# A change to a kernel

A Trainium2 kernel in raw Bass. Each change is traced through the code before it is run; then its result is given, and at the end why.

## The inputs

From the reference program:

~~~python
D_MODEL = 1024
BATCH = 1
SEQ = 256
DEPTH = 1
DEC_BATCH = 8
DEC_SEQ = 1
PAST_LEN = 1024
PAGE_SIZE = 128
R_HEADS = 4
R_DK = 128
R_DV = 256
R_CHUNK = 128
A_HEADS = 8
A_DH = 128
MOBA_BLOCK = 256
MOBA_TOPK = 3
Q_CHUNK = 64
ROPE_THETA = 10000.0
N_GROUPS = 4
EXPERTS_PER_GROUP = 8
N_EXPERTS = N_GROUPS * EXPERTS_PER_GROUP
D_EXPERT = 256
TOP_K_INNER = 2
EPS = 1e-6
R_QK_W = R_HEADS * R_DK
R_V_W = R_HEADS * R_DV
A_W = A_HEADS * A_DH
D_IN = 2 * R_QK_W + 2 * R_V_W + 3 * A_W + 2 * D_MODEL
kernel_name = 'retention_moba_hier_moe_step'
_drawn_inputs = setup_inputs
def setup_inputs(seed: int = 0) -> dict:
    key = jax.random.key(seed)
    ks = jax.random.split(key, 20)
    n_pages = PAST_LEN // PAGE_SIZE
    n_used = DEC_BATCH * n_pages
    n_pool = (n_used * 5 + 3) // 4
    perm = jax.random.permutation(ks[0], n_pool)
    page_table = perm[:n_used].reshape(DEC_BATCH, n_pages).astype(jnp.int32)
    f32 = jnp.float32
    nrm = lambda k, shape, s: jax.random.normal(k, shape, f32) * s
    return {
        'x_prompt': nrm(ks[1], (BATCH, SEQ, D_MODEL), 1.0),
        'x_sample': nrm(ks[2], (DEC_BATCH, DEC_SEQ, D_MODEL), 1.0),
        'cache_k': nrm(ks[3], (DEPTH, n_pool, PAGE_SIZE, A_HEADS, A_DH), 1.0),
        'cache_v': nrm(ks[4], (DEPTH, n_pool, PAGE_SIZE, A_HEADS, A_DH), 1.0),
        'state_ret': nrm(ks[5], (DEPTH, DEC_BATCH, R_HEADS, R_DK, R_DV), 0.1),
        'page_table': page_table,
        'norm_mix': 1.0 + nrm(ks[6], (DEPTH, D_MODEL), 0.02),
        'w_in': nrm(ks[7], (DEPTH, D_MODEL, D_IN), D_MODEL ** -0.5),
        'w_ret_o': nrm(ks[8], (DEPTH, R_V_W, D_MODEL), R_V_W ** -0.5),
        'w_att_o': nrm(ks[9], (DEPTH, A_W, D_MODEL), A_W ** -0.5),
        'w_o': nrm(ks[10], (DEPTH, D_MODEL, D_MODEL), D_MODEL ** -0.5),
        'norm_ffn': 1.0 + nrm(ks[11], (DEPTH, D_MODEL), 0.02),
        'w_router_group': nrm(ks[12], (DEPTH, D_MODEL, N_GROUPS), D_MODEL ** -0.5),
        'b_router_group': nrm(ks[13], (DEPTH, N_GROUPS), 0.01),
        'w_router_expert': nrm(ks[14], (DEPTH, D_MODEL, N_GROUPS, EXPERTS_PER_GROUP), D_MODEL ** -0.5),
        'b_router_expert': nrm(ks[15], (DEPTH, N_GROUPS, EXPERTS_PER_GROUP), 0.01),
        'w_gate': nrm(ks[16], (DEPTH, N_EXPERTS, D_MODEL, D_EXPERT), D_MODEL ** -0.5),
        'w_up': nrm(ks[17], (DEPTH, N_EXPERTS, D_MODEL, D_EXPERT), D_MODEL ** -0.5),
        'w_down': nrm(ks[18], (DEPTH, N_EXPERTS, D_EXPERT, D_MODEL), D_EXPERT ** -0.5),
        'norm_final': 1.0 + nrm(ks[19], (D_MODEL,), 0.02),
    }
def setup_inputs(seed=0):
    import zlib
    import numpy as np
    out = dict(_drawn_inputs(seed))
    spreads = {}
    factors = {'b_router_group': 8.0, 'b_router_expert': 5.99, 'norm_final': 2.826}
    for name, (base, spread) in spreads.items():
        noise = np.random.default_rng([zlib.crc32(name.encode()), seed]).standard_normal(out[name].shape)
        drawn = base * np.exp(spread * noise) if base else spread * noise
        out[name] = __import__('jax').numpy.asarray(drawn.astype(out[name].dtype))
    for name, factor in factors.items():
        out[name] = (out[name] * factor).astype(out[name].dtype)
    return out
~~~

## The kernel

This version passes the check below. Parts that the changes do not touch are left out, as marked.

~~~python
from contextlib import ExitStack
import numpy as np
import concourse.bass as bass
from concourse import mybir
from concourse.alu_op_type import AluOpType as ALU
ACT = mybir.ActivationFunctionType
AX = mybir.AxisListType
F32 = mybir.dt.float32
I32 = mybir.dt.int32
P = 128
DM = 1024
KT = DM // P
S = 256
NB = 8
T = S + NB
RH, RDV = 4, 256
AH, DH = 8, 128
# ... lines 18 to 20 left out
G, EPG = 4, 8
NE = G * EPG
DE = 256
FB = DE // P
CAP = 32
# ... lines 26 to 32 stand in the diff
BIG = 1.0e30
NOWHERE = 4096
SETS = 7
EPS = 1e-6
TOPK = 3
ROWS = (P, P, NB)
_WIDTHS = [("ident", P), ("ones", P), ("upper", P), ("causal", 3 * P), ("rmask", RH * P), ("rdec", RH * P),
           ("kdec", RH), ("rope", 2 * T), ("diag", NB * NB), ("own", AH), ("spread", NB * AH), ("edge", EDGES), ("slot", CAP),
           ("order", NE), ("val", 6), ("tile", XT), ("before", 16), ("after", 16)]
# ... lines 42 to 46 left out
def shape_constants():
# ... lines 48 to 71 left out
    put("tile", np.tile(np.arange(XT), (P, 1)))
# ... lines 73 to 75 left out
    put("before", np.tile((m < n).reshape(1, -1), (P, 1)))
    put("after", np.tile((m > n).reshape(1, -1), (P, 1)))
    put("spread", np.repeat(np.eye(NB), AH, 1), NB)
    return c
LD = [float(np.log(1.0 - 2.0 ** (-5.0 - h))) for h in range(RH)]
RING = 6
# ... lines 82 to 84 left out
N_O = DM // UC
# ... lines 86 to 97 left out
AT = {u: i for i, u in enumerate(UNITS)}
# ... lines 99 to 125 left out
def build(nc, x_prompt, x_sample, cache_k, cache_v, state_ret, page_table, norm_mix, w_in, w_ret_o, w_att_o,
# ... lines 127 to 129 left out
    with ctx:
# ... lines 131 to 134 left out
        def sem(name):
# ... lines 136 to 140 left out
        ring = [ring_all[:, i, :] for i in range(RING)]
# ... lines 142 to 144 left out
        gain = sb("gain", [P, DM])
# ... lines 146 to 149 left out
        xs = sb("xs", [P, 3, DM])
# ... lines 151 to 153 left out
        zdec_all = sb("zdec", [P, 4096])
# ... lines 155 to 172 left out
        st = sb("st", [P, 16])
# ... lines 174 to 217 left out
        down_of = lambda e: last_down if e == NE - 1 else down_w[e % SETS]
        xgT = [gain[:, 512 * i:512 * (i + 1)] for i in range(2)]
# ... lines 220 to 223 left out
        h2n = (gain, rows_a, rows_b)
        fbuf = [ring[i][:, 0:DM] for i in range(4)]
        fsam, fsq = ring[4][0:NB, 0:DM], ring[4][0:NB, DM:2 * DM]
        qrow, krow = zdec[:, 0:DM], zdec[:, DM:2 * DM]
# ... lines 228 to 230 left out
        texp_i = sb("texp_i", [1, XT + 1], I32)
# ... lines 232 to 248 left out
        onA, onB, xB = small(P, 6, CAP), small(P, 6, NE), small(P, 6, XT)
        xA = onA
        posE, wE, xBw, selx = small(P, 3, NE), small(P, 3, NE), small(P, 6, XT), prod
        dest, wrap, xbase = small(P, NT), small(P, NT), small(P, NE)
        xcnt, xtmp, xcnt_b = small(NE, 1), small(NE, 1), small(NE, P)
        xcum, xt2, xexp = small(1, NE), small(1, NE), small(1, XT + 1)
        assert r_at[0] <= 2048
        zps = [pb(f"zps{i}", [P, 512]) for i in range(2)]
        nps = [pb(f"nps{i}", [P, 512]) for i in range(2)]
        bps = pb("bps", [P, 1024])
        mps = pb("mps", [P, 1024])
        accs = [bps, mps]
# ... lines 261 to 264 left out
        (s_x, s_const, s_tab, s_router_in) = map(sem, ("x_in", "const_in", "page_table_in", "router_in"))
        s_ident, s_gT, s_wre, h_sq, h_rs, h_row = map(sem, ("ident_in", "gain_column_in", "router_expert_in", "h_square", "h_rsqrt", "h_root_row"))
        slot_in = [sem(f"slot_in{i}") for i in range(RING)]
        v_soon_in = [sem(f"v_soon_in{i}") for i in range(V_SOON)]
        k_in = [sem(f"k_in{i}") for i in range(KRING)]
        v_used, page_done, dve, acts = map(sem, ("v_used", "page_done", "dve_chain", "act_chain"))
        h_ready, hT_ps, hT_done = map(sem, ("h_ready", "hT_ps", "hT_done"))
        z_ready, zt_done, n_ready, n_done = map(sem, ("z_ready", "zt_done", "n_ready", "n_done"))
        z_free = [sem(f"z_free{i}") for i in range(2)]
        rope_done, pchain = map(sem, ("rope_done", "pool_chain"))
        q_out, v_out = map(sem, ("q_rows_out", "v_rows_out"))
        qb_in = [sem(f"qb_in{i}") for i in range(2)]
        vb_in = [[sem(f"vb_in{i}{c}") for c in range(2)] for i in range(2)]
        out_done = sem("out_done")
        a_S, a_P, a_PT, a_PTc, a_O, a_Oc, a_mx, a_ex = map(sem, (
            "a_S", "a_P", "a_PT", "a_PTc", "a_O", "a_Oc", "a_mx", "a_ex"))
        r_B, r_Bc, r_Bs, r_qd, r_C, r_fin, r_N, r_X, r_Xc, r_silu, r_st = map(sem, (
            "r_B", "r_Bc", "r_Bs", "r_qd", "r_C", "r_fin", "r_N", "r_X", "r_Xc", "r_silu", "r_st"))
        r_root = sem("r_root")
        d_S, d_O, d_mul, d_N, d_X, d_Xc, d_qm = map(sem, (
            "d_S", "d_O", "d_mul", "d_N", "d_X", "d_Xc", "d_qm"))
        st_in = [sem(f"st_in{i}") for i in range(3)]
        st_out = [sem(f"st_out{i}") for i in range(3)]
        f_S, f_mx, f_ex, f_P, f_PT, f_PTc, f_att, f_new, f_nT = map(sem, (
            "f_S", "f_mx", "f_ex", "f_P", "f_PT", "f_PTc", "f_att", "f_new", "f_nT"))
        m_done, h2_out, pw_zero, f_vo, f_own = map(sem, ("m_done", "h2_out", "pw_zero", "f_vo", "f_own"))
        x_T, x_Tc, y_T, wr_done, l_T, l_Tc, t_log, h2_root = map(sem, (
            "x_T", "x_T_copied", "y_T", "router_scaled", "logits_T", "logits_T_copied", "t_log", "h2_root"))
        y_sq, t_oh, t_pos, t_lhs, t_idx, t_e2 = map(sem, (
            "y_square", "t_oh", "t_pos", "t_lhs", "t_idx", "t_e2"))
        t_exp, t_tabs = map(sem, (
            "t_exp", "t_tabs"))
        x_in2 = [sem(f"xg_in{i}") for i in range(2)]
        e_T, e_Tc, e_GU, e_sg, e_ac, e_H, e_Hc, e_D, e_Dc = map(sem, (
            "e_T", "e_Tc", "e_GU", "e_sg", "e_ac", "e_H", "e_Hc", "e_D", "e_Dc"))
        e_pick, e_pickT, e_pickTc, e_S, e_Sc, e_C = map(sem, ("e_pick", "e_pickT", "e_pickTc", "e_S", "e_Sc", "e_C"))
        gu_in = [sem(f"gate_up_in{i}") for i in range(SETS)]
        d_in = [sem(f"down_in{i}") for i in range(SETS)]
# ... lines 303 to 309 stand in the diff
            for t in range(2):
                sp.dma_start(xs[:, t, :], x_prompt[0, P * t:P * (t + 1), :]).then_inc(s_x, 16)
            sp.dma_start(xs[0:NB, 2, :], x_sample.rearrange("b s d -> (b s) d")).then_inc(s_x, 16)
            sp.dma_start(ptab[:, :], page_table.rearrange("b n -> (b n)").rearrange("(o n) -> o n", o=1)).then_inc(s_tab, 16)
            def slot_free(n):
# ... lines 315 to 324 left out
            def col_unit(n, w, c, inner):
                src = w.rearrange("(p k) c -> p k c", k=KT) if inner else w.rearrange("(k p) c -> p k c", p=P)
                unit(n, ring[n % RING][:, :].rearrange("p (k c) -> p k c", k=KT), src[:, :, c:c + UC])
# ... lines 328 to 342 left out
            def value_pages(j, out, signal):
                for k in range(2):
                    pid = sp.value_load(ptab[0:1, 2 * j + k:2 * j + k + 1], min_val=0, max_val=NPOOL - 1)
                    sp.dma_start(out[:, DM * k:DM * (k + 1)],
                                 cache_v[0, bass.ds(pid, 1)].rearrange("o s h d -> (o s) (h d)")).then_inc(signal, 16)
            for n, (kind, j) in enumerate(UNITS):
# ... lines 349 to 352 left out
                elif kind == "v":
                    slot_free(n)
                    value_pages(j, ring[n % RING], slot_in[n % RING])
# ... lines 356 to 369 left out
            def gate_up_in(b, e):
                for a, w in enumerate((w_gate, w_up)):
# ... lines 372 to 404 left out
            def next_down(e):
                sp.wait_ge(e_D, 2 * ((e - SETS) // 4 + 1))
                down_in(e % SETS, e)
            downs = SETS
            for e in range(SETS, NE):
                sp.wait_ge(e_GU, e + 1 - SETS)
# ... lines 411 to 416 left out
            sp.wait_ge(e_D, 2 * ((NE - 2 - SETS) // 4 + 1))
            sp.wait_ge(residual_read, 1)
            for half, signals in enumerate((d_in, None)):
                for e in range(NE - 4, NE):
                    sp.dma_start(down_of(e).rearrange("p (f n) -> p f n", f=FB)[:, :, 512 * half:512 * (half + 1)],
                                 w_down[0, bass.ds(e, 1), :, 512 * half:512 * (half + 1)].rearrange("o (f p) n -> p (o f) n", p=P)
                                 ).then_inc(signals[e % SETS] if signals else d_last, 16)
            sp.wait_ge(t_exp, 1)
            extra = sp.value_load(texp_i[0:1, XT:XT + 1], min_val=0, max_val=XT)
            with sp.If(extra > 0):
                with sp.Fori(0, XT // 2) as j:
                    for a in range(2):
# ... lines 429 to 431 left out
                        sp.wait_ge(e_D, j * 4 + (2 * NQUAD + 2 * a))
                        down_in(a, ex)
                sp.wait_ge(e_GU, NE + XT)
            sp.wait_ge(e_GU, NE)
            sp.dma_start(gain[:, :], norm_final.rearrange("(o d) -> o d", o=1).partition_broadcast(P)
                         .rearrange("p o d -> p (o d)")).then_inc(fgain, 16)
            for n, t in enumerate((0, 1)):
                sp.wait_ge(o_x[t], 1)
                sp.dma_start(y_prompt[0, P * t:P * (t + 1), :], fbuf[2 + t]).then_inc(o_w, 16)
            sp.wait_ge(o_w, 48)
        @block.gpsimd
        def _(pool):
            link_n = [0]
            def link(ins):
                link_n[0] += 1
                ins.then_inc(pchain, 1)
                pool.wait_ge(pchain, link_n[0])
# ... lines 449 to 455 left out
            for lo, hi in ((0, 584), (648, DM)):
# ... lines 457 to 487 left out
            pool.dma_start(v_rows, dret[:, DM:2 * DM]).then_inc(v_out, 16)
# ... lines 489 to 510 left out
            for p in range(NPAIR):
# ... lines 512 to 515 left out
            pool.wait_ge(t_exp, 1)
            extra = pool.value_load(texp_i[0:1, XT:XT + 1], min_val=0, max_val=XT)
            pool.wait_ge(t_idx, 2)
            with pool.If(extra > 0):
                with pool.Fori(0, XT) as j:
                    pool.wait_ge(e_T, j + NPAIR)
                    pool.tensor_copy(tcol[:, 0:1], tidx_i[:, bass.ds(j + NE, 1)]).then_inc(pchain, 1)
                    pool.wait_ge(pchain, j + (base + 1))
                    pool.sem_inc(past_wait, 1)
                    gather(0, xg[0][0:CAP, :], tcol[0:CAP, 0:1])
# ... lines 526 to 535 stand in the diff
        @block.scalar
        def _(act):
            act.dma_start(gT[:, :], norm_mix.rearrange("o (p k) -> p (o k)", k=KT)).then_inc(s_gT, 16)
            act.dma_start(cst[:, 0:2 * P], consts[:, 0:2 * P]).then_inc(s_ident, 16)
            act.dma_start(cst[:, 2 * P:CW], consts[:, 2 * P:CW]).then_inc(s_const, 16)
            def load_x():
                for t in range(2):
                    act.dma_start(xs[:, t, :], x_prompt[0, P * t:P * (t + 1), :]).then_inc(s_x, 16)
                act.dma_start(xs[0:NB, 2, :], x_sample.rearrange("b s d -> (b s) d")).then_inc(s_x, 16)
            chain = [0]
            def link(ins):
                chain[0] += 1
                ins.then_inc(acts, 1)
                act.wait_ge(acts, chain[0])
# ... lines 550 to 552 left out
            act.activation(qb[0][:, :], xs[:, 1, :], ACT.Square, accum_out=st[:, 13:14]).then_inc(h_sq, 1)
            act.wait_ge(s_gT, 16)
            for k in range(KT):
                act.wait_ge(hT_ps, k + 1)
                act.activation(hT[:, k, :], (zps + nps)[k % 4][:, 0:T], ACT.Copy, scale=gT[:, k:k + 1]).then_inc(hT_done, 1)
# ... lines 558 to 562 left out
            def rows_of(j, q):
                act.wait_ge(n_ready, j + 1)
                ps = nps[j % 2][:, 0:384].rearrange("p (t d) -> p t d", t=3)
# ... lines 566 to 568 left out
                elif q < 24:
                    copy(zatt[:, :, c:c + P], ps[:, 0:2, :]).then_inc(n_done, 1)
                    copy(zdec[0:NB, c:c + P], ps[0:NB, 2, :]).then_inc(n_done, 1)
                elif q < 32:
                    a, r = COL["kdec"][0], q - 28
                    for t in range(2):
                        act.activation(kdd[:, t, r, :], ps[:, t, :], ACT.Copy, scale=cst[:, a + r:a + r + 1]).then_inc(n_done, 1)
# ... lines 576 to 581 left out
            def own_copy(m):
# ... lines 583 to 587 left out
                z, ps = zt[m % 2], zps[m % 2]
                if m in ROTATED:
                    scale = DH ** -0.5 if m < 8 or 24 <= m < 28 else 1.0
                    act.activation(z[:, :], ps[:, 0:T], ACT.Copy, scale=scale)
                    act.activation(zs[m % 2][0:64, :], ps[64:128, 0:T], ACT.Copy, scale=scale)
                    act.activation(zs[m % 2][64:128, :], ps[0:64, 0:T], ACT.Copy, scale=scale).then_inc(zt_done, 1)
# ... lines 594 to 597 left out
            def next_weights(n):
                src = w_in[0].rearrange("(p k) c -> p k c", k=KT)[:, :, in_column(n):in_column(n) + UC]
                act.dma_start(ring[n % RING][:, :].rearrange("p (k c) -> p k c", k=KT), src).then_inc(slot_in[n % RING], 16)
            def attention(s):
# ... lines 602 to 608 left out
                if k == 1:
                    if h < AH:
                        act.wait_ge(a_mx, h + 1)
                        for t, (lo, hi) in enumerate(((0, 128), (128, 384))):
                            act.activation(sm[:, lo:hi], sm[:, lo:hi], ACT.Exp, bias=st[:, t:t + 1],
                                           accum_out=st[:, 2 + t:3 + t]).then_inc(a_ex, 1)
# ... lines 615 to 617 left out
            def retention(m):
                for r in range(RH):
# ... lines 620 to 626 left out
                    if k == 5:
                        act.wait_ge(r_root, r + 1)
                        for t in range(2):
                            act.activation(zret[:, t, 2048 + RDV * r:2048 + RDV * (r + 1)], lo[:, 256 * t:256 * (t + 1)],
                                           ACT.Identity, bias=gst[:, r % 2, 22 + t:23 + t],
                                           scale=gst[:, r % 2, 18 + t:19 + t]).then_inc(r_N, 1)
                        act.wait_ge(r_fin, r + 1)
                        act.dma_start(ret_prompt[0, 0, r], sfin[r]).then_inc(r_st, 16)
            for m in range(2 * N_IN):
# ... lines 636 to 642 left out
                elif m < 48:
                    copy(retT[:, m - 40, :], zps[m % 2][:, 0:T]).then_inc(zt_done, 1)
                else:
                    act.activation(sigT[:, m - 48, :], zps[m % 2][:, 0:T], ACT.Sigmoid).then_inc(z_free[m % 2], 1)
# ... lines 647 to 654 left out
                if m + 1 in SAMPLE_AT:
                    b = SAMPLE_AT.index(m + 1)
                    act.wait_ge(st_in[b % 3], 16 * (b // 3 + 1))
                    for h in range(RH):
                        act.activation(stt[b % 3][:, h, :], stt[b % 3][:, h, :], ACT.Copy,
                                       scale=float(np.exp(LD[h]))).then_inc(d_mul, 1)
            act.wait_ge(f_mx, 1)
            act.activation(sc64, sc64, ACT.Exp, bias=sm64[:, 2:3], accum_out=sm64[:, 3:4]).then_inc(f_ex, 1)
# ... lines 663 to 671 left out
            for k in range(KT):
                act.wait_ge(x_T, k + 1)
                copy(xT[:, k, :], zps[k % 2][:, 0:T]).then_inc(x_Tc, 1)
            act.wait_ge(r_st, 16 * RH)
            act.wait_ge(v_used, N_V)
            copy(vo, nps[0][:, :]).then_inc(f_vo, 1)
            for k in range(8):
# ... lines 679 to 683 left out
                copy(zt[m % 2][:, :], zps[m % 2][:, 0:T]).then_inc(zt_done, 1)
                if k == 6:
                    act.wait_ge(n_done, 2 * (N_ROWS + 6))
                    for t in (0, 2):
                        act.activation(h2n[t][0:ROWS[t], 0:768], xs[0:ROWS[t], t, 0:768], ACT.Square,
                                       accum_out=st[0:ROWS[t], 6 + t:7 + t]).then_inc(y_sq, 1)
# ... lines 690 to 692 left out
            for t, r in enumerate(ROWS):
                link(act.activation(h2n[t][0:r, :], xs[0:r, t, :], ACT.Copy, scale=st[0:r, 9 + t:10 + t]))
# ... lines 695 to 697 left out
            def silu(par, n):
                act.wait_ge(e_GU, n)
                act.activation(hid[par], nps[par][:, 0:64], ACT.Silu).then_inc(e_sg, 1)
            def h_copy(par, q, i, n, used):
# ... lines 702 to 704 left out
                copy(acT[q % 2][:, 64 * i:64 * (i + 1)], nps[par][:, 256:256 + FB * CAP]).then_inc(e_Hc, 1)
            def y_copy(bank, rows, half, n):
                act.wait_ge(e_D, n)
                copy(ysb[rows, 512 * half:512 * (half + 1)], bank[rows, :]).then_inc(e_Dc, 1)
            def pick_copy(q, rows, n):
                act.wait_ge(e_pickT, n)
# ... lines 711 to 723 stand in the diff
                with act.Fori(0, XT) as j:
                    silu(0, j + (NE + 1))
                    h_copy(0, 0, 0, j + (NE + 1), None)
                    pick_copy(0, CAP, j + (NQUAD + 1))
                    for half in range(2):
                        y_copy(zps[1], slice(0, CAP), half, j * 2 + (2 * NQUAD + half + 1))
# ... lines 730 to 745 stand in the diff
        @block.tensor
        def _(pe):
            pe.wait_ge(s_ident, 16)
            def tr(out, in_, rows):
                return pe.transpose(out, in_, ident[0:rows, 0:rows])
            def all_tiles(ps, src, k):
                for t, r in enumerate(ROWS):
                    mm = tr(ps[:, P * t:P * t + r], src[0:r, t, k:DM:KT], r)
                return mm
            pe.wait_ge(s_x, 48)
            for k in range(KT):
                if k >= 4:
                    pe.wait_ge(hT_done, k - 3)
                all_tiles((zps + nps)[k % 4], xs, k).then_inc(hT_ps, 1)
            pe.wait_ge(h_rs, 1)
            for t, r in enumerate(ROWS):
                mm = pe.matmul(bps[:, P * t:P * t + r], st[0:r, 9 + t:10 + t].to_broadcast([r, P]), ident[0:r, 0:r],
# ... lines 763 to 766 left out
            def features(n, fb, m, rhs):
                if fb == 0:
                    pe.wait_ge(slot_in[n % RING], slot_value(n))
                w = ring[n % RING][:, :].rearrange("p (k c) -> p k c", k=KT)
                for k in range(KT):
                    if m == 0:
                        pe.wait_ge(h_ready, k + 1)
                    mm = pe.matmul(zps[m % 2][:, 0:T], w[:, k, P * fb:P * (fb + 1)], rhs[:, k, :],
                                   start=(k == 0), stop=(k == KT - 1))
                mm.then_inc(z_ready, 1)
            def rows_out(j):
                if j >= 2:
                    pe.wait_ge(n_done, 2 * (j - 1))
                return [nps[j % 2][:, P * t:P * (t + 1)] for t in range(3)]
# ... lines 781 to 796 left out
            def last_rows(k):
                pe.wait_ge(zt_done, 48 + k + 1)
                out = rows_out(N_ROWS + k)
                for t, r in enumerate(ROWS):
# ... lines 801 to 1007 left out
            def tile_rows():
                pe.wait_ge(t_lhs, 4)
                row_table(bps[:, 768:768 + XT], xA, xB)
            def x_tr(par, x_value, copied, picked, rows):
                if copied is not None:
                    pe.wait_ge(e_Tc, copied)
# ... lines 1014 to 1017 left out
                for k in range(KT):
                    at = slice(2 * CAP * par, 2 * CAP * par + rows)
                    mm = pe.transpose(zps[0][:, 2 * CAP * k:2 * CAP * k + rows], xg[par][0:rows, k:DM:KT], ident[at, at])
                mm.then_inc(e_T, 1)
            def gate_up(par, x, b, x_copied, landed):
                pe.wait_ge(e_Tc, x_copied)
                pe.wait_ge(gu_in[b], landed)
                w = gate_up_w[b].rearrange("p a (k f) -> p a k f", k=KT)
                for k in range(KT):
                    for q in range(TILES):
                        f = P * (q % 2) + 64 * (q // 2)
                        mm = pe.matmul(nps[par][CAP * q:CAP * (q + 1), 0:P].rearrange("p (a f) -> p a f", a=2),
# ... lines 1030 to 1032 left out
            def h_tr(par, n):
                pe.wait_ge(e_ac, n)
                pe.sem_inc(past_wait, 1)
                for h in range(2):
                    at = slice(64 * h, 64 * (h + 1))
                    mm = pe.matmul(nps[par][at, 256:256 + 64], hid[par][at, :], ident[at, at], start=True, stop=True,
                                   tile_position=(64 * h, 64 * h))
                mm.then_inc(e_H, 1)
            def down(bank, q, experts, half, h_copied):
                pe.wait_ge(e_Hc, h_copied)
                for b, landed, _ in experts:
                    pe.wait_ge(d_in[b], landed)
                pe.sem_inc(past_wait, 1)
                for f in range(FB):
                    for i, (_, _, w) in enumerate(experts):
                        mm = pe.matmul(bank[CAP * i:CAP * (i + 1), 0:512], acT[q % 2][:, 64 * i + CAP * f:64 * i + CAP * (f + 1)],
                                       w.rearrange("p (f n) -> p f n", f=FB)[:, f, 512 * half:512 * (half + 1)],
                                       start=(f == 0), stop=(f == FB - 1), tile_position=(0, CAP * i), skip_group_check=True)
                mm.then_inc(e_D, 1)
            def pick_turn(q, rows, n, x_copied):
                pe.wait_ge(e_pick, n)
                pe.wait_ge(e_Tc, x_copied)
                pe.sem_inc(past_wait, 1)
                for t, r in enumerate(ROWS):
                    mm = tr(zps[0][0:rows, P * t:P * t + r], pick[q % 2][0:r, t, 0:rows], r)
                mm.then_inc(e_pickT, 1)
            def add_rows(t, q, half, rows):
                return pe.matmul(accs[t][:, 512 * half:512 * (half + 1)], pickT[q % 2][0:rows, P * t:P * (t + 1)],
                                 ysb[0:rows, 512 * half:512 * (half + 1)], start=False, stop=True, skip_group_check=True)
            def sample_rows(bank, q, half, rows):
                pe.matmul(bank[0:NB, :], pickT[q % 2][0:rows, S:T], ysb[0:rows, 512 * half:512 * (half + 1)],
                          start=True, stop=True).then_inc(e_S, 1)
            y_n, s_n = [0], [0]
            def quad_half(q, half):
                pe.wait_ge(e_pickTc, q + 1)
                pe.wait_ge(e_Dc, 2 * q + half + 1)
                for t in range(2):
                    add_rows(t, q, half, P)
                pe.wait_ge(e_Dc, y_n[0])
                if s_n[0]:
                    pe.wait_ge(e_Sc, s_n[0])
                sample_rows(zps[1], q, half, P)
                s_n[0] += 1
            def residual_in():
                pe.wait_ge(t_idx, 2)
                for t in range(2):
                    for half in range(2):
                        mm = pe.matmul(accs[t][:, 512 * half:512 * (half + 1)], ident, xs[:, t, 512 * half:512 * (half + 1)],
                                  start=True, stop=True, skip_group_check=True)
                mm.then_inc(residual_read, 1)
            def pair_x(p):
                x_tr(p % 2, 16 * (p // 2 + 1), p if p >= 1 else None, (p - 1) // 2 if p >= 3 else None, 2 * CAP)
            def expert_gate_up(e):
# ... lines 1086 to 1098 stand in the diff
            pair_x(0)
            for e in range(NE):
# ... lines 1101 to 1109 stand in the diff
                    if at == e:
                        quad_half(q, half)
                if e == 2:
                    tile_base()
                if e == 4:
                    tile_rows()
                if e == 7:
                    residual_in()
            q = NQUAD - 1
            quad_down(q, 0)
# ... lines 1120 to 1127 stand in the diff
            add_rows(0, q, 1, P).then_inc(e_C, 1)
            add_rows(1, q, 1, P).then_inc(e_C, 1)
            pe.wait_ge(t_exp, 1)
            extra = pe.value_load(texp_i[0:1, XT:XT + 1], min_val=0, max_val=XT)
            with pe.If(extra > 0):
                with pe.Fori(0, XT // 2) as j:
                    for a in range(2):
                        x_tr(0, j * 32 + 16 * (a + NPAIR // 2 + 1), j * 2 + (a + NPAIR), j * 2 + (a + NQUAD), CAP)
                        gate_up(0, xgT[0], a, j * 2 + (a + NPAIR + 1), j * 32 + 32 * (-(-NE // SETS) + 1))
                        h_tr(0, j * 2 + (a + NE + 1))
                        pick_turn(0, CAP, j * 2 + (a + NQUAD + 1), j * 2 + (a + NPAIR + 1))
                        pe.wait_ge(e_Sc, j * 4 + (2 * a + 2 * NQUAD))
                        for half in range(2):
                            if half:
                                pe.wait_ge(e_Dc, j * 4 + (2 * a + 2 * NQUAD + 1))
                            down(zps[1], 0, [(a, j * 16 + 16 * (-(-NE // SETS) + 1), down_w[a])], half, j * 2 + (a + NE + 1))
                        pe.wait_ge(e_pickTc, j * 2 + (a + NQUAD + 1))
                        pe.wait_ge(e_Dc, j * 4 + (2 * a + 2 * NQUAD + 2))
                        pe.sem_inc(past_wait, 1)
                        for half in range(2):
                            for t in range(2):
                                mm = add_rows(t, 0, half, CAP)
                            if half:
                                mm.then_inc(e_C, 1)
                            sample_rows((zps, nps)[half][1], 0, half, CAP)
        @block.vector
        def _(v):
            chain = [0]
            def link(ins):
                chain[0] += 1
                ins.then_inc(dve, 1)
                v.wait_ge(dve, chain[0])
# ... lines 1160 to 1171 left out
            link(v.memset(st[:, 14:15], 1.0))
            v.wait_ge(s_x, 48)
            link(v.tensor_tensor_reduce(junkx[:, :], xs[:, 0, :], xs[:, 0, :], 1.0, 0.0, ALU.mult, ALU.add, st[:, 12:13]))
            link(v.tensor_tensor_reduce(junkx[0:NB, :], xs[0:NB, 2, :], xs[0:NB, 2, :], 1.0, 0.0, ALU.mult, ALU.add,
                                        st[0:NB, 14:15]))
            v.wait_ge(h_sq, 1)
            hx, hy, ht = st[:, 12:15], st[:, 9:12], st[:, 6:9]
            link(v.tensor_scalar(hx, hx, 1.0 / DM, EPS, ALU.mult, ALU.add))
# ... lines 1180 to 1197 left out
            def a_max(h):
# ... lines 1199 to 1202 left out
                v.tensor_reduce(st[:, 0:1], sm[:, 0:128], AX.X, ALU.max, negate=True)
                link(v.tensor_reduce(st[:, 1:2], sm[:, 128:384], AX.X, ALU.max, negate=True))
                v.sem_inc(a_mx, 1)
            def a_scale(h):
                v.wait_ge(a_ex, 2 * (h + 1))
                link(v.reciprocal(st[:, 4:6], st[:, 2:4]))
                v.tensor_scalar(sm[:, 0:128], sm[:, 0:128], st[:, 4:5], None, ALU.mult)
                link(v.tensor_scalar(sm[:, 128:384], sm[:, 128:384], st[:, 5:6], None, ALU.mult))
# ... lines 1211 to 1319 left out
            v.tensor_tensor(w1, w1, cc("before", 64), ALU.mult)
            link(v.tensor_tensor(w2, w2, cc("after", 64), ALU.mult))
# ... lines 1322 to 1343 left out
            for k in range(8):
                m = 64 + k
                v.wait_ge(z_ready, m + 1)
                v.tensor_tensor(mT[:, k, :], zps[m % 2][:, 0:T], sigT[:, k, :], ALU.mult).then_inc(z_free[m % 2], 1)
# ... lines 1348 to 1354 left out
            for k in range(8):
                m = 72 + k
                v.wait_ge(z_ready, m + 1)
                v.tensor_tensor(mtmp[k % 2], zps[m % 2][:, 0:T], sigT[:, 8 + k, :], ALU.mult).then_inc(z_free[m % 2], 1)
# ... lines 1359 to 1432 left out
            d, w = rows_from(bps[0:2 * CAP, 768:768 + NE], slice(0, 2 * CAP), 0, NE)
            link(v.tensor_scalar(w, d, T - 0.5, -float(T), ALU.is_gt, ALU.mult))
            for i in range(2):
                at = slice(CAP * i, CAP * (i + 1))
                ins = v.tensor_tensor(tidx_i[at, 0:NPAIR], w[at, i:NE:2], d[at, i:NE:2], ALU.add)
            link(ins)
            v.sem_inc(t_idx, 1)
            d, w = rows_from(bps[:, 768:768 + NE], slice(0, P), 0, NE)
# ... lines 1441 to 1461 left out
            def tile_tables():
                v.wait_ge(t_pos, 3)
                link(v.tensor_copy(xbase, mps[:, 640:640 + NE]))
                link(v.tensor_copy(xexp[:, XT:XT + 1], mps[0:1, 704:705]))
# ... lines 1466 to 1474 left out
                link(v.tensor_tensor(xB, cc("tile").unsqueeze(1).to_broadcast([P, 6, XT]),
                                     tile6.unsqueeze(2).to_broadcast([P, 6, XT]), ALU.is_equal))
                for k in range(2):
                    ins = v.tensor_tensor(xBw[:, 3 * k:3 * k + 3, :], xB[:, 3 * k:3 * k + 3, :],
                                          wk[:, k, :].unsqueeze(2).to_broadcast([P, 3, XT]), ALU.mult)
                link(ins)
                link(v.tensor_tensor(xB, xB, cc("val").unsqueeze(2).to_broadcast([P, 6, XT]), ALU.mult))
                link(v.tensor_tensor(xA, cc("slot").unsqueeze(1).to_broadcast([P, 6, CAP]),
                                     slot6.unsqueeze(2).to_broadcast([P, 6, CAP]), ALU.is_equal))
# ... lines 1484 to 1489 stand in the diff
                link(v.tensor_copy(texp_i[:, :], xexp))
                v.sem_inc(t_exp, 1)
            def tile_rows():
                v.wait_ge(t_tabs, 2)
                d, w = rows_from(bps[:, 768:768 + XT], slice(0, P), NE, NT)
# ... lines 1495 to 1497 left out
            def x_copy(par, n, rows):
                v.wait_ge(e_T, n)
                v.tensor_tensor(xgT[par].rearrange("p (k s) -> p k s", k=KT)[:, :, 0:rows],
                                zps[0][:, :].rearrange("p (k s) -> p k s", k=KT)[:, :, 0:rows],
                                fT[:, :].unsqueeze(2).to_broadcast([P, KT, rows]), ALU.mult).then_inc(e_Tc, 1)
            def hidden(par, n):
                v.wait_ge(e_sg, n)
                v.tensor_tensor(hid[par], hid[par], nps[par][:, 64:128], ALU.mult).then_inc(e_ac, 1)
            def pick_rows(q):
# ... lines 1507 to 1511 left out
                of = slice(4 * q, 4 * (q + 1))
                link(v.tensor_tensor(out, slots, posE[:, :, of].unsqueeze(3).to_broadcast(shape), ALU.is_equal))
                v.tensor_tensor(out, out, wE[:, :, of].unsqueeze(3).to_broadcast(shape), ALU.mult).then_inc(e_pick, 1)
            def sample_add(bank, half, n):
                v.wait_ge(e_S, n)
                at = xs[0:NB, 2, 512 * half:512 * (half + 1)]
                v.tensor_tensor(at, at, bank[0:NB, :], ALU.add).then_inc(e_Sc, 1)
            x_copy(0, 1, 2 * CAP)
            for e in range(NE):
                hidden(e % 2, e + 1)
                if e % 2 == 0 and e // 2 + 1 < NPAIR:
                    x_copy((e // 2 + 1) % 2, e // 2 + 2, 2 * CAP)
                if e == 0:
                    token_weights()
                if e % 4 == 1:
                    pick_rows(e // 4)
                if e == 1:
                    tile_counts()
# ... lines 1530 to 1542 stand in the diff
                with v.Fori(0, XT) as j:
                    x_copy(0, j + (NPAIR + 1), CAP)
                    hidden(0, j + (NE + 1))
                    v.wait_ge(e_pickT, j + NQUAD)
                    v.sem_inc(past_wait, 1)
                    shape = [P, 6, CAP]
                    v.tensor_tensor(selx, xA, xBw[:, :, bass.ds(j, 1)].to_broadcast(shape), ALU.mult).then_inc(e_selx, 1)
                    v.wait_ge(e_selx, j + 1)
                    v.sem_inc(past_wait, 1)
                    v.tensor_tensor(pick[0][:, :, 0:CAP], selx[:, 0:3, :], selx[:, 3:6, :], ALU.add).then_inc(e_pick, 1)
                    for half in range(2):
                        sample_add((zps, nps)[half][1], half, j * 2 + (2 * NQUAD + half + 1))
# ... lines 1555 to 1572 stand in the diff
_OUT = [(1, S, DM), (NB, 1, DM), (1, 1, S, AH, DH), (1, 1, S, AH, DH), (1, 1, RH, P, RDV), (1, NB, 1, AH, DH),
        (1, NB, 1, AH, DH), (1, NB, RH, P, RDV)]
def kernel(**inputs):
    import concourse.bacc as bacc
    from concourse.bass_utils import run_bass_kernel_spmd
# ... lines 1578 to 1585 left out
    for i, shape in enumerate(_OUT):
# ... lines 1587 to 1590 left out
~~~

## The check

Each version is built for the chip and then run in the instruction-level simulator with its race detector on. The run must end, and the outputs must be finite and agree with the reference within bounds. A version can fail by a data race, a semaphore race, a deadlock, NaN or inf, wrong values, a read of memory that it has not written, or a refusal by the build. The simulator fills memory that was never written with NaN and refuses most reads of bytes that still belong to an earlier tile.

## Change 1, to the kernel above

~~~diff
--- before.py
+++ after.py
@@ -26,7 +26,7 @@
 TILES = P // CAP
 NPAIR = NE // 2
 NQUAD = NE // 4
-ADD_AT = {(q, half): 4 * q + 6 + half + 2 * (q == 0) for q in range(NQUAD - 1) for half in range(2)}
+ADD_AT = {(q, half): 4 * q + 6 + half + 2 * (q == 0) for q in range(NQUAD - 2) for half in range(2)}
 EDGES = (T - 1) // CAP
 XT = (2 * T) // (CAP + 1)
 NT = NE + XT
@@ -303,7 +303,7 @@
         o_w, d_last, past_wait = map(sem, ("o_w", "down_last", "past_wait"))
         o_x = [sem(f"o_x{t}") for t in range(3)]
         f_sq, f_gained, f_root, e_selx = map(sem, ("final_square", "final_gained", "final_root", "e_selx"))
-        fgain, residual_read = map(sem, ("fgain", "residual_read"))
+        fgain, residual_read, half_sum, f_again = map(sem, ("fgain", "residual_read", "half_sum", "final_square_again"))
         block = ctx.enter_context(nc.Block())
         @block.sync
         def _(sp):
@@ -526,10 +526,10 @@
                 pool.wait_ge(e_Sc, 2 * NQUAD + 2 * XT)
             pool.wait_ge(e_Sc, 2 * NQUAD)
             pool.wait_ge(fgain, 16)
-            pool.tensor_tensor(fbuf[1][0:NB, :], xs[0:NB, 2, :], gain[0:NB, :], ALU.mult).then_inc(f_gained, 1)
+            pool.tensor_tensor(fbuf[1][0:NB, 0:512], xs[0:NB, 2, 0:512], gain[0:NB, 0:512], ALU.mult).then_inc(f_gained, 1)
             pool.wait_ge(f_root, 1)
             pool.wait_ge(f_gained, 1)
-            pool.tensor_scalar(fsam, fbuf[1][0:NB, :], st[0:NB, 11:12], None, ALU.mult).then_inc(o_x[2], 1)
+            pool.tensor_scalar(fsam[:, 0:512], fbuf[1][0:NB, 0:512], st[0:NB, 11:12], None, ALU.mult).then_inc(o_x[2], 1)
             pool.wait_ge(out_done, 16 * 6)
             for i in range(3):
                 pool.wait_ge(st_out[i], 16 * len(range(i, NB, 3)))
@@ -711,13 +711,23 @@
                 copy(pickT[q % 2][0:rows, :], zps[0][0:rows, 0:T]).then_inc(e_pickTc, 1)
             for e in range(NE):
                 silu(e % 2, e + 1)
-                if e >= 5 and e % 4 in (1, 2):
+                if 5 <= e < NE - 3 and e % 4 in (1, 2):
                     y_copy(zps[1], slice(0, P), e % 4 - 1, 2 * (e // 4 - 1) + e % 4)
+                if e == NE - 3:
+                    y_copy(zps[1], slice(0, P), 0, 2 * NQUAD - 3)
+                    y_copy(zps[0], slice(0, P), 1, 2 * NQUAD - 2)
                 h_copy(e % 2, e // 4, e % 4, e + 1, 2 * (e // 4 - 1) if e >= 8 else None)
                 if e % 4 == 2:
                     pick_copy(e // 4, P, e // 4 + 1)
-            for half, bank in enumerate((zps[1], nps[0])):
-                y_copy(bank, slice(0, P), half, 2 * NQUAD - 1 + half)
+            def square(t, half):
+                at = slice(512 * half, 512 * (half + 1))
+                return act.activation(zdec_all[:, DM * t:DM * (t + 1)][:, at], accs[t][:, at], ACT.Square, scale=1.0 / 32,
+                                      accum_out=st[:, 6 + t + 6 * half:7 + t + 6 * half])
+            y_copy(zps[1], slice(0, P), 0, 2 * NQUAD - 1)
+            for t in range(2):
+                act.wait_ge(half_sum, t + 1)
+                square(t, 0).then_inc(f_sq, 1)
+            y_copy(nps[0], slice(0, P), 1, 2 * NQUAD)
             act.wait_ge(t_exp, 1)
             extra = act.value_load(texp_i[0:1, XT:XT + 1], min_val=0, max_val=XT)
             with act.If(extra > 0):
@@ -730,16 +740,14 @@
                     act.wait_ge(e_C, j + 3)
                     act.wait_ge(e_Sc, j * 2 + (2 * NQUAD + 2))
                     act.sem_inc(past_wait, 1)
-            act.wait_ge(t_exp, 1)
-            def square(t):
+                for t in range(2):
+                    square(t, 0).then_inc(f_again, 1)
+            for t in range(2):
                 act.wait_ge(e_C, t + 1)
-                act.activation((fbuf[0], ring[5][:, 0:DM])[t], accs[t][:, :], ACT.Square,
-                               accum_out=st[:, 12 + t:13 + t]).then_inc(f_sq, 1)
-            square(0)
-            square(1)
+                square(t, 1).then_inc(f_sq, 1)
             act.wait_ge(f_root, 1)
             act.activation(fbuf[2], xs[:, 0, :], ACT.Copy, scale=st[:, 9:10]).then_inc(o_x[0], 1)
-            act.wait_ge(o_x[2], 1)
+            act.wait_ge(o_x[2], 2)
             act.dma_start(y_sample.rearrange("b s d -> (b s) d"), fsam).then_inc(o_w, 16)
             act.wait_ge(o_w, 48)
             act.wait_ge(r_st, 16 * RH)
@@ -1086,13 +1094,16 @@
                 gate_up(e % 2, xgT[e // 2 % 2][:, CAP * (e % 2):], e % SETS, e // 2 + 1, 32 * (e // SETS + 1))
             def quad_down(q, half):
                 last = q == NQUAD - 1 and half == 1
+                turned_bank = q == NQUAD - 2 and half == 1
                 if last:
                     pe.wait_ge(d_last, 64)
-                if y_n[0] and not last:
+                if turned_bank:
+                    pe.wait_ge(e_Tc, NPAIR)
+                elif y_n[0] and not last:
                     pe.wait_ge(e_Dc, y_n[0])
-                if s_n[0]:
+                if s_n[0] and not turned_bank:
                     pe.wait_ge(e_Sc, s_n[0])
-                down(nps[0] if last else zps[1], q, [(e % SETS, 16 * (e // SETS + 1), down_of(e)) for e in range(4 * q, 4 * q + 4)],
+                down(nps[0] if last else zps[0] if turned_bank else zps[1], q, [(e % SETS, 16 * (e // SETS + 1), down_of(e)) for e in range(4 * q, 4 * q + 4)],
                      half, 4 * q + 4)
                 y_n[0] += 1
             pe.wait_ge(t_idx, 1)
@@ -1101,9 +1112,15 @@
                 expert_gate_up(e)
                 if e % 2 == 0 and e // 2 + 1 < NPAIR:
                     pair_x(e // 2 + 1)
-                if e >= 5 and e % 4 in (1, 2):
+                if 5 <= e < NE - 3 and e % 4 in (1, 2):
                     quad_down(e // 4 - 1, e % 4 - 1)
+                if e == NE - 3:
+                    quad_down(NQUAD - 2, 0)
+                    quad_down(NQUAD - 2, 1)
                 h_tr(e % 2, e + 1)
+                if e == NE - 3:
+                    quad_half(NQUAD - 2, 0)
+                    quad_half(NQUAD - 2, 1)
                 if e % 4 == 2:
                     pick_turn(e // 4, P, e // 4 + 1, min(e // 2 + 2, NPAIR))
                 for (q, half), at in ADD_AT.items():
@@ -1120,8 +1137,8 @@
             pe.wait_ge(e_pickTc, NQUAD)
             pe.wait_ge(e_Dc, 2 * NQUAD - 1)
             sample_rows(zps[1], q, 0, P)
-            add_rows(0, q, 0, P)
-            add_rows(1, q, 0, P)
+            add_rows(0, q, 0, P).then_inc(half_sum, 1)
+            add_rows(1, q, 0, P).then_inc(half_sum, 1)
             quad_down(q, 1)
             pe.wait_ge(e_Dc, 2 * NQUAD)
             sample_rows(nps[1], q, 1, P)
@@ -1484,6 +1501,7 @@
                 v.sem_inc(t_lhs, 1)
             def tile_experts():
                 link(v.memset(st[:, 14:15], 1.0))
+                link(v.memset(st[:, 8:9], 1.0))
                 for j in range(XT):
                     link(v.tensor_scalar(xt2[:, 0:NE - 1], xbase[0:1, 1:NE], j + 0.5, None, ALU.is_lt))
                     link(v.tensor_reduce(xexp[:, j:j + 1], xt2[:, 0:NE - 1], AX.X, ALU.add))
@@ -1530,13 +1548,22 @@
                 for (q, half), at in ADD_AT.items():
                     if at == e:
                         sample_add(zps[1], half, 2 * q + half + 1)
+                if e == NE - 3:
+                    sample_add(zps[1], 0, 2 * NQUAD - 3)
+                    sample_add(zps[1], 1, 2 * NQUAD - 2)
                 if e == 3:
                     tile_tables()
                 if e == 5:
                     tile_rows()
                 if e == 9:
                     tile_experts()
+            def sample_square(half, n):
+                v.wait_ge(e_Sc, n)
+                at = slice(512 * half, 512 * (half + 1))
+                return v.tensor_tensor_reduce(zdec_all[0:NB, 2 * DM:3 * DM][:, at], xs[0:NB, 2, at], xs[0:NB, 2, at], 1.0 / DM, 0.0,
+                                              ALU.mult, ALU.add, st[0:NB, 8 + 6 * half:9 + 6 * half])
             sample_add(zps[1], 0, 2 * NQUAD - 1)
+            link(sample_square(0, 2 * NQUAD - 1))
             sample_add(nps[1], 1, 2 * NQUAD)
             extra = v.value_load(texp_i[0:1, XT:XT + 1], min_val=0, max_val=XT)
             with v.If(extra > 0):
@@ -1555,18 +1582,23 @@
                     v.wait_ge(e_C, j + 3)
                     v.wait_ge(e_Sc, j * 2 + (2 * NQUAD + 2))
                     v.sem_inc(past_wait, 1)
-            v.wait_ge(e_Sc, 2 * NQUAD)
+                sample_square(0, 2 * NQUAD + 2 * XT).then_inc(f_again, 1)
+                v.wait_ge(f_again, 3)
             v.wait_ge(fgain, 16)
-            link(v.tensor_tensor_reduce(fsq, xs[0:NB, 2, :], xs[0:NB, 2, :], 1.0, 0.0, ALU.mult, ALU.add, st[0:NB, 14:15]))
-            v.wait_ge(f_sq, 1)
-            link(v.tensor_tensor(xs[:, 0, :], accs[0][:, :], gain[:, :], ALU.mult))
-            v.wait_ge(f_sq, 2)
-            fx, fr, ft = st[:, 12:15], st[:, 9:12], st[:, 6:9]
-            link(v.tensor_scalar(fx, fx, 1.0 / DM, EPS, ALU.mult, ALU.add))
+            for half in range(2):
+                v.wait_ge(f_sq, 1 + 2 * half)
+                v.tensor_tensor(xs[:, 0, 512 * half:512 * (half + 1)], accs[0][:, 512 * half:512 * (half + 1)],
+                                gain[:, 512 * half:512 * (half + 1)], ALU.mult)
+            link(sample_square(1, 2 * NQUAD))
+            v.wait_ge(f_sq, 4)
+            fx, fr, ft = st[:, 12:15], st[:, 9:12], st[:, 3:6]
+            link(v.scalar_tensor_tensor(out=fx, in0=fx, scalar=EPS, in1=st[:, 6:9], op0=ALU.add, op1=ALU.add))
             roots(fr, fx, ft)
             v.sem_inc(f_root, 1)
             v.scalar_tensor_tensor(out=fbuf[3], in0=accs[1][:, :], scalar=st[:, 10:11], in1=gain[:, :],
                                    op0=ALU.mult, op1=ALU.mult).then_inc(o_x[1], 1)
+            v.scalar_tensor_tensor(out=fsam[:, 512:1024], in0=xs[0:NB, 2, 512:1024], scalar=st[0:NB, 11:12],
+                                   in1=gain[0:NB, 512:1024], op0=ALU.mult, op1=ALU.mult).then_inc(o_x[2], 1)
 _IN = ["x_prompt", "x_sample", "cache_k", "cache_v", "state_ret", "page_table", "norm_mix", "w_in", "w_ret_o", "w_att_o",
        "w_o", "norm_ffn", "w_router_group", "b_router_group", "w_router_expert", "b_router_expert", "w_gate", "w_up",
        "w_down", "norm_final"]
~~~

### Trace

1. The diff in order.
 - `ADD_AT` loses quad 6.
 - Semaphores `half_sum` and `f_again` are new.
 - Pool scales only columns 0:512 of `fsam`.
 - ACT: at e=29 both halves of quad 6 are copied, half 1 from `zps[0]`. `square(t, half)` writes junk to `zdec_all` and sums to `st` 6, 7, 12, 13. It is repeated under `If`, and `o_x[2]` is awaited at 2.
 - PE: `quad_down(6, 1)` targets `zps[0]`. Both halves and both `quad_half(6, ·)` run at e=29, and `half_sum` is incremented.
 - DVE: `st[:, 8:9]` memset, `sample_add` moved, `sample_square`, a split final norm with scratch `st[:, 3:6]`, and the second half of `fsam`.

2. Counts. NE=32, NPAIR=16, NQUAD=8. `ADD_AT` now ends with (5,0) at 26 and (5,1) at 27. At e=29 `y_n`=12 and `s_n`=12. `quad_down(6, 0)` waits e_Dc 12 and e_Sc 12, and gives e_D 13. `quad_down(6, 1)` gives e_D 14. ACT waits 2*8-3=13 and 14, and DVE waits e_S 13 and 14. After it `y_n`=14 and `s_n`=14, so quad 7 still gives e_D 15 and 16. Every count matches.

3. Is `zps[0]` free when `down(zps[0], ...)` writes? Its users are the x transposes and `pick_turn`. `pair_x(15)` is issued at e=28 and passes picked=(15-1)//2=7, so the copy of pick 6 is meant to precede it; the wait on that argument sits in unprinted lines of `x_tr`. Then `pe.wait_ge(e_Tc, NPAIR)` asks for 16, which is DVE's `x_copy` of pair 15 at e=28. The next writer is `pick_turn(7)` at e=30; before it `quad_half(6, 1)` waits `e_Dc >= 14`, the ACT copy out of `zps[0]`. Both ends are closed, and the dropped e_Sc wait concerned only `zps[1]`.

4. Can e=29 deadlock? PE: gate_up(29), downs 13 and 14, h_tr (e_ac 30), quad_half twice. ACT: silu (e_GU 30), copies 13 and 14, h_copy (e_H 30). DVE: hidden (e_sg 30), pick_rows(7), sample_adds 13 and 14. Downs need e_Hc 28, given at e=27. The h_tr needs hidden(30), which precedes the sample_adds. `quad_half(6, 1)` needs e_Sc 13, from DVE after e_S 13. Down weights 24..27: `next_down(27)` needs only e_D 12, reached at e=26. No cycle results.

5. Is `ysb` overwritten while read? Copy 13 follows e_D 13, which PE issues after `quad_half(5, 1)` at e=27. Copy 15 follows e_D 15, after both quad 6 halves. The Trainium skill's TensorE page says matmuls start and complete in program order, so those reads precede. For `zps[1]`, `sample_rows(6, 0)` waits e_Dc 14 and (6,1) waits e_Sc 13; `quad_down(7, 0)` waits e_Sc 14. Safe.

6. The tail. PE increments `half_sum` after `add_rows(0, 7, 0)` and `add_rows(1, 7, 0)`, before `quad_down(7, 1)`. ACT does copy 15, squares half 0, then copy 16. PE waits on e_Dc 16 only after giving `half_sum` and e_D 16, so no circle forms.

7. Do the early squares collide in PSUM? `bps` and `mps` are 1024 fp32, two 2 KiB banks each. While ACT reads columns 0:512 of `bps`, PE may still write those of `mps`, another bank; beside either half 0 square it may write `nps[0]`, and `nps[1]` and columns 512:1024 come only later; the PSUM page of the Trainium skill makes collision a matter of bank and quadrant. DVE reads `accs[0]` half 0 after f_sq 1 and half 1 after f_sq 3, so it never reads beside ACT's square of the same bank. `accs[1]` is read after f_sq 4. Order of f_sq: (0,0), (1,0), (0,1), (1,1).

8. Is the arithmetic kept? Scale 1/32 squared is 1/1024=1/DM. Row sums lie in `st` 6, 7, 8 for half 0 and 12, 13, 14 for half 1. The sample sums carry 1.0/DM. Then fx = (st[12:15] + EPS) + st[6:9], the same mean plus EPS. The prompt columns cover all partitions; rows 8..127 of columns 8 and 14 hold 1.0 from the memsets at e=9, so nothing unwritten is read.

9. Does a fresh `st` writer meet an old reader? Columns 6:9 were scratch of the first norm and took sums of the second; ACT used its result before the expert loop. Columns 3:6 were attention accumulators. fr is 9:12 and ft 3:6, disjoint from fx. `link(sample_square(0, ...))` and `link(sample_square(1, ...))` settle columns 8 and 14 before the sum, and f_sq 4 settles ACT's. The e_Sc waits inside `sample_square` cover the RAW on `xs`.

10. Who owns `zdec_all` at half_sum time? Its aliases are mostly left out. It is 4096 columns, equal to one gate/up set (2 × 8 × 256); `qrow` and `krow` were decode rows. If it is a gate/up set, PE's last read (e=31) precedes half_sum 1, and DVE's e_Sc 15 follows likewise. Pending output DMAs from these rows or quad 7 down weights would be harmed, but no printed line places either there at that time. This cannot be closed from the print.

11. Sample output. Pool writes `fsam[:, 0:512]` and DVE writes 512:1024, each incrementing `o_x[2]`; ACT waits 2, which needs both. DVE's write follows f_sq 4, hence e_C 2 and every down. Pool's `fbuf[1]` write keeps its e_Sc 16 wait. All operands are SBUF at partition 0.

12. Overflow branch: half 0 squares are redone after the last e_C and e_Sc; f_again gets 2 from ACT and 1 from DVE, and DVE waits 3 before its reads. PE's first extra accumulate waits on a pick copy that ACT issues after the early squares. The removed `t_exp` wait duplicates the one before `value_load`, and the removed e_Sc wait reappears in `sample_square(1, 16)`.

13. Weighing: no fault was met. The riskiest new access is the down product into `zps[0]`, closed by `pe.wait_ge(e_Tc, NPAIR)` before and e_Dc 14 after. The residual doubt is the junk in `zdec_all`, whose aliases are unprinted; a data race would be the way it fails. A pass is expected.

Verdict before the run: it passes the check (chance of passing: 80 in 100).

### Result

The version passed the check. It also gave the right result on a Trainium2 chip.

## Why change 1 passed

A near version deadlocked:

~~~text
DeadlockException: Deadlock detected!
simulate(): machine quiescent with 6 timeline(s) still parked — deadlock:
  Core 0: DVE waits for an instruction of its own.
  The program has branches, so an instruction said to be still to come may never run.
  Core 0: DVE is stuck at I-8758 (EventSemaphore, just before kernel.py:1595): dve_chain (Sem126) is 272 and must be >= 273. DVE I-8759 (TensorScalarPtr, kernel.py:1595) would add 1, but comes 1 instruction after this wait, on the same engine; 11 more instructions would add to it.
[cut]
~~~

From that version to this one:

~~~diff
--- before.py
+++ after.py
@@ -1561,8 +1561,8 @@
                 v.wait_ge(e_Sc, n)
                 at = slice(512 * half, 512 * (half + 1))
-                link(v.tensor_tensor_reduce(zdec_all[0:NB, 2 * DM:3 * DM][:, at], xs[0:NB, 2, at], xs[0:NB, 2, at], 1.0 / DM, 0.0, ALU.mult, ALU.add,
-                                            st[0:NB, 8 + 6 * half:9 + 6 * half]))
+                return v.tensor_tensor_reduce(zdec_all[0:NB, 2 * DM:3 * DM][:, at], xs[0:NB, 2, at], xs[0:NB, 2, at], 1.0 / DM, 0.0,
+                                              ALU.mult, ALU.add, st[0:NB, 8 + 6 * half:9 + 6 * half])
             sample_add(zps[1], 0, 2 * NQUAD - 1)
-            sample_square(0, 2 * NQUAD - 1)
+            link(sample_square(0, 2 * NQUAD - 1))
             sample_add(nps[1], 1, 2 * NQUAD)
             extra = v.value_load(texp_i[0:1, XT:XT + 1], min_val=0, max_val=XT)
@@ -1583,6 +1583,6 @@
                     v.wait_ge(e_Sc, j * 2 + (2 * NQUAD + 2))
                     v.sem_inc(past_wait, 1)
-                sample_square(0, 2 * NQUAD + 2 * XT)
-                v.wait_ge(f_again, 2)
+                sample_square(0, 2 * NQUAD + 2 * XT).then_inc(f_again, 1)
+                v.wait_ge(f_again, 3)
             v.wait_ge(fgain, 16)
             for half in range(2):
@@ -1590,5 +1590,5 @@
                 v.tensor_tensor(xs[:, 0, 512 * half:512 * (half + 1)], accs[0][:, 512 * half:512 * (half + 1)],
                                 gain[:, 512 * half:512 * (half + 1)], ALU.mult)
-            sample_square(1, 2 * NQUAD)
+            link(sample_square(1, 2 * NQUAD))
             v.wait_ge(f_sq, 4)
             fx, fr, ft = st[:, 12:15], st[:, 9:12], st[:, 3:6]
~~~

The place where the change could most easily have broken is the recomputed sample square under `with v.If(extra > 0):`. `link` counts in Python: each call adds 1 to `chain[0]` while the code is built and waits for that total on `dve_chain`. An increment inside a branch that does not run is still counted, so every later `link` waits for one too many.

The near version had `link` inside `sample_square`, so the call in the branch raised the count. Its message fits: `dve_chain` is 272 and must be at least 273, and the next increment that it names stands behind the wait on the same engine. Likely the branch was skipped and a later `link`, after the branch, met the shortfall of one.

This version returns the instruction. The two calls outside the branch are wrapped, `link(sample_square(0, 2 * NQUAD - 1))` and `link(sample_square(1, 2 * NQUAD))`. The one inside uses `.then_inc(f_again, 1)`, and `v.wait_ge(f_again, 3)` stands in the same branch: two increments from ACT's loop and one from DVE, all raised only when the branch is taken. The rule comes from the code of `link`; the message confirms it.

The trace in hindsight. The forecast was right. Step 12 came nearest: it counted f_again as 2 from ACT plus 1 from DVE against the wait of 3, which recounts correctly. It did not ask why that call avoids `link`, so the chain count across the branch, the real risk, went untested; step 9's "link(sample_square(0, ...))" only used it for ordering. Step 9 is wrong in detail: of columns 3:6 of `st` only column 3 took an attention accumulator, while columns 4 and 5 held the reciprocals that `a_scale` writes, and all three were later scratch of the second norm; its conclusion is not affected. The result settles step 10's doubt about `zdec_all` for this run: no race was reported in the simulator, and the chip result was right. Steps 3 and 10 rested on left-out lines, the waits in `x_tr` and the aliases of `zdec_all`; step 9's account of the earlier uses of `st` rested partly on such lines too.

To carry over. Where a helper counts semaphore increments while the code is built, check that no call to it stands inside a runtime branch that may be skipped, and that a wait on branch-only increments stands in that branch.
